# A change to a kernel

A Trainium2 kernel in Tile for eight cores. Each change is traced through the code before it is run; then its result is given, and at the end why.

## The inputs

From the reference program:

~~~python
D_MODEL = 1024
BATCH = 1
SEQ = 1024
DEPTH = 1
N_META = 16
D_MIX = D_MODEL
D_SC = D_MIX // 2
D_CF = D_MIX - D_SC
N_GROUPS_SC = 8
N_GROUPS_CF = 8
SC_WIDTH = 3
CF_WIDTH = 31
D_IN = 3 * D_SC + 2 * D_CF
PEER_HEADS = 8
PEER_N_KEYS = 128
PEER_N_EXPERTS = PEER_N_KEYS * PEER_N_KEYS
PEER_D_KEY = 256
PEER_D_HALF = PEER_D_KEY // 2
PEER_TOPK = 16
PEER_CHUNK = 256
EPS = 1e-6
kernel_name = "hymba_conv_peer_block"
_drawn_inputs = setup_float32
def setup_float32(seed: int = 0) -> dict:
    key = jax.random.key(0)
    ks = jax.random.split(key, 20)
    f32 = jnp.float32
    nrm = lambda k, shape, s: (jax.random.normal(k, shape, f32) * s)
    gain = lambda k, shape: 1.0 + 0.02 * jax.random.normal(k, shape, f32)
    return {
        "x": nrm(ks[0], (BATCH, SEQ, D_MODEL), 1.0),
        "meta_tokens": nrm(ks[1], (N_META, D_MODEL), 1.0),
        "norm_mix_g": gain(ks[2], (DEPTH, D_MODEL)),
        "w_in": nrm(ks[3], (DEPTH, D_MODEL, D_IN), D_MODEL ** -0.5),
        "sc_conv_w": nrm(ks[4], (DEPTH, SC_WIDTH, D_SC), SC_WIDTH ** -0.5),
        "cf_conv_w": nrm(ks[5], (DEPTH, CF_WIDTH, D_CF), CF_WIDTH ** -0.5),
        "cf_conv_b": nrm(ks[6], (DEPTH, D_CF), 0.02),
        "cf_ln_g": gain(ks[7], (DEPTH, D_CF)),
        "cf_ln_b": nrm(ks[8], (DEPTH, D_CF), 0.02),
        "out_norm_g_sc": gain(ks[9], (DEPTH, D_SC)),
        "out_norm_g_cf": gain(ks[10], (DEPTH, D_CF)),
        "w_out": nrm(ks[11], (DEPTH, D_MIX, D_MODEL), D_MIX ** -0.5),
        "norm_ffn_g": gain(ks[12], (DEPTH, D_MODEL)),
        "peer_w_q": nrm(ks[13], (DEPTH, D_MODEL, PEER_HEADS * PEER_D_KEY), D_MODEL ** -0.5),
        "peer_sub_keys": nrm(ks[14], (DEPTH, PEER_HEADS, 2, PEER_N_KEYS, PEER_D_HALF), PEER_D_HALF ** -0.5),
        "peer_u": nrm(ks[15], (DEPTH, PEER_N_EXPERTS, D_MODEL), D_MODEL ** -0.5),
        "peer_v": nrm(ks[16], (DEPTH, PEER_N_EXPERTS, D_MODEL), PEER_HEADS ** -0.5),
        "final_norm_g": gain(ks[17], (D_MODEL,)),
    }
def setup_float32(seed=0):
    import zlib
    import numpy as np
    out = dict(_drawn_inputs(seed))
    spreads = {}
    factors = {'cf_ln_g': 8.695,
     'cf_ln_b': 9.595,
     'out_norm_g_sc': 10.845,
     'out_norm_g_cf': 9.925,
     'norm_ffn_g': 10.172,
     'final_norm_g': 8.335}
    for name, (base, spread) in spreads.items():
        noise = np.random.default_rng([zlib.crc32(name.encode()), seed]).standard_normal(out[name].shape)
        drawn = base * np.exp(spread * noise) if base else spread * noise
        out[name] = __import__('jax').numpy.asarray(drawn.astype(out[name].dtype))
    for name, factor in factors.items():
        out[name] = (out[name] * factor).astype(out[name].dtype)
    return out
def setup_inputs():
    return {k: jnp.asarray(v).astype(jnp.bfloat16) for k, v in setup_float32(0).items()}
~~~

## The kernel

This version passes the check below. Lines that stand in the diff are not repeated here, as marked.

~~~python
from concourse import mybir
import concourse.bass as bass
from concourse.masks import make_identity
from concourse.kernels.custom_comms import mesh
BF = mybir.dt.bfloat16
F32 = mybir.dt.float32
U32 = mybir.dt.uint32
Alu = mybir.AluOpType
Act = mybir.ActivationFunctionType
AX = mybir.AxisListType
CORES = ("core_a", "core_b", "hbm")
G8 = [list(range(8))]
KB = 1024
EPS = 1e-6
NCH = 4
TC = 32
NCAND = 112
def input_shard_spec():
    return {"peer_u": (None, CORES, None), "peer_v": (None, CORES, None)}
def kernel(tc, ins, outs):
# ... lines 21 to 27 stand in the diff
        tc.sbuf_pool(name="big", bufs=1) as big,
        tc.psum_pool(name="psum", bufs=1) as pp,
    ):
        def S(shape, dt, name, bufs=1):
            return sm.tile(shape, dt, name=name, bufs=bufs)
        def B(shape, dt, name, kb):
            return big.tile(shape, dt, name=name, offset=int(kb * KB))
        def MM(name="mm"):
            return pp.tile([128, 512], F32, name=name, tag="mm", bufs=4)
        def TP(name="tp"):
            return pp.tile([128, 8, 128], BF, name=name, tag="tp", bufs=2)
        def CV(name="cv"):
            return pp.tile([128, 512], F32, name=name, tag="cv", bufs=2)
        xo = S([128, 1024], BF, "xo")
        nc.sync.dma_start(out=xo[:], in_=ins["x"][0, bass.ds(pid * 128, 128), :])
        ha = B([32, 1024], BF, "ha", 122)
        hb = B([32, 1024], BF, "hb", 124)
        nc.vector.memset(ha[:], 0.0)
        nc.vector.memset(hb[:], 0.0)
        nc.sync.dma_start(out=ha[:], in_=ins["x"][0, bass.ds((pid * 128 + 992) % 1024, 32), :],
# ... lines 48 to 62 stand in the diff
            nc.sync.dma_start(out=Win[g0][:], in_=ins["w_in"][0, :, g0:g0 + 512].rearrange("(k p) c -> p k c", p=128))
            if i == 1:
                cb = B([1, 512], BF, "cb", 127.5)
                nc.sync.dma_start(out=cb[:], in_=ins["cf_conv_b"][:, :])
                lng = B([128, 512], BF, "lng", 130)
# ... lines 68 to 82 stand in the diff
        mhalf = S([128, 1], F32, "mhalf")
# ... lines 84 to 89 stand in the diff
            nc.vector.tensor_scalar(out=t[p0:p1, :], in0=ms, scalar1=scale, scalar2=eps, op0=Alu.mult, op1=Alu.add)
            nc.gpsimd.tensor_tensor(out=r[p0:p1, :], in0=t[p0:p1, :], in1=mhalf[p0:p1, :], op=Alu.pow)
            return r
        junk = B([128, 1024], F32, "junk", 146)
        ssx = S([128, 1], F32, "ssx")
        nc.scalar.activation(out=junk[:], in_=xo[:], func=Act.Square, accum_out=ssx[:])
        halo = B([32, 1024], BF, "halo", 132)
        nc.vector.tensor_tensor(out=halo[:], in0=ha[:], in1=hb[:], op=Alu.add)
        ssh = S([128, 1], F32, "ssh")
        junk2 = B([32, 1024], F32, "junk2", 142)
        nc.scalar.activation(out=junk2[:], in_=halo[:], func=Act.Square, accum_out=ssh[0:32, :])
# ... lines 101 to 111 stand in the diff
        hn = B([32, 1024], BF, "hn", 136)
        nc.vector.tensor_scalar(out=xn[:], in0=xo[:], scalar1=rx[:], scalar2=None, op0=Alu.mult)
        rh = rstd_of(ssh[0:32, :], 0, 32, "rh", 1.0 / 1024, EPS)
        nc.vector.tensor_scalar(out=hn[:], in0=halo[:], scalar1=rh[0:32, :], scalar2=None, op0=Alu.mult)
        hnT = B([128, 8, 160], BF, "hnT", 138)
        t1 = TP()
        for k in range(8):
            nc.tensor.transpose(t1[:, k, :], xn[:, k * 128:(k + 1) * 128], ident[:])
        nc.vector.tensor_tensor(out=hnT[:, :, 32:160], in0=t1[:],
                                in1=vT[:, 0:8].unsqueeze(2).broadcast_to([128, 8, 128]), op=Alu.mult)
        t2 = TP()
        for k in range(8):
            nc.tensor.transpose(t2[:, k, 0:32], hn[:, k * 128:(k + 1) * 128], ident[0:32, 0:32])
        nc.vector.tensor_tensor(out=hnT[:, :, 0:32], in0=t2[:, :, 0:32],
                                in1=vT[:, 0:8].unsqueeze(2).broadcast_to([128, 8, 32]), op=Alu.mult)
        diag = B([128, 136, 128], BF, "diag", 40)
        dcf = diag[:, 0:124, :].rearrange("p (j c) n -> p j c n", c=4)
        wcf = wT[:, 0:124].rearrange("p (j c) -> p j c", c=4)
        def pool_taps(o, w, n):
# ... lines 131 to 150 stand in the diff
            for k in range(8):
# ... lines 152 to 158 stand in the diff
            pg.append(proj(2048, (2 * half, 2 * half + 1)))
            th.append(B([128, 320], F32, f"th{half}", 146 + 2 * half))
            nc.scalar.activation(out=th[half][:], in_=pg[half][:, 0:320], func=Act.Tanh, scale=0.5)
            act_taps(1 + half)
        act_taps(3)
        dve_taps(0)
        dve_taps(1)
        for half in range(2):
            pa = proj(1536, (2 * half, 2 * half + 1))
# ... lines 168 to 173 stand in the diff
            for j in range(31):
                nc.tensor.matmul(pcf[:, ct * 128:(ct + 1) * 128], lhsT=ucf[:, ct, 2 + j:130 + j], rhs=diag[:, j * 4 + ct, :],
                                 start=False, stop=j == 30)
        bst = S([128, 6], F32, "bst")
        bag = S([128, 2], F32, "bag")
        nc.vector.bn_stats(out=bst[:], in_=pcf[:])
        nc.vector.bn_aggr(out=bag[:], in_=bst[:])
        rln = rstd_of(bag[:, 1:2], 0, 128, "rln", 1.0, EPS)
        z = B([128, 512], F32, "z", 162)
        nc.vector.tensor_scalar(out=z[:], in0=pcf[:], scalar1=bag[:, 0:1], scalar2=rln[:], op0=Alu.subtract, op1=Alu.mult)
        nc.vector.tensor_tensor(out=z[:], in0=z[:], in1=lng[:], op=Alu.mult)
        nc.vector.tensor_tensor(out=z[:], in0=z[:], in1=lnb[:], op=Alu.add)
# ... lines 186 to 200 stand in the diff
        yn = B([128, 1024], BF, "yn", 160)
        nc.scalar.activation(out=tz[:], in_=z[:], func=Act.Square, accum_out=scf[:])
        rcf = rstd_of(scf[:], 0, 128, "rcf", 1.0 / 512, 4 * EPS)
        nc.vector.tensor_scalar(out=yn[:, 512:1024], in0=z[:], scalar1=rcf[:], scalar2=None, op0=Alu.mult)
        pbg = MM("pbg")
        for k in range(8):
            nc.tensor.matmul(pbg[:], lhsT=hnT[:, k, 32:160], rhs=Win[512][:, k, :], start=k == 0, stop=k == 7)
        bgs = B([128, 512], F32, "bgs", 156)
        nc.scalar.copy(out=bgs[:], in_=pbg[:])
# ... lines 210 to 216 stand in the diff
        ssc = S([128, 1], F32, "ssc")
        nc.scalar.activation(out=bgs[:], in_=ysc[:], func=Act.Square, accum_out=ssc[:])
        yT = B([128, 8, 128], BF, "yT", 166)
        def y_T(hf):
            t3 = TP()
            for k in range(4):
                nc.tensor.transpose(t3[:, k, :], yn[:, (4 * hf + k) * 128:(4 * hf + k + 1) * 128], ident[:])
            nc.vector.tensor_tensor(out=yT[:, 4 * hf:4 * hf + 4, :], in0=t3[:, 0:4, :],
                                    in1=vT[:, 8 + 4 * hf:12 + 4 * hf].unsqueeze(2).broadcast_to([128, 4, 128]), op=Alu.mult)
# ... lines 226 to 237 stand in the diff
            for hf in range(2):
                nc.tensor.matmul(ph[hf][:], lhsT=yT[:, k, :], rhs=Wout[:, k, hf * 512:(hf + 1) * 512], start=k == 4, stop=False)
        y_T(0)
        ss2 = S([128, 2], F32, "ss2")
        junk3 = B([128, 1024], F32, "junk3", 146)
        for hf in range(2):
            for k in range(4):
                nc.tensor.matmul(ph[hf][:], lhsT=yT[:, k, :], rhs=Wout[:, k, hf * 512:(hf + 1) * 512], start=False, stop=k == 3)
            nc.vector.tensor_tensor(out=h[:, hf * 512:(hf + 1) * 512], in0=xo[:, hf * 512:(hf + 1) * 512], in1=ph[hf][:], op=Alu.add)
            nc.scalar.activation(out=junk3[:, hf * 512:(hf + 1) * 512], in_=h[:, hf * 512:(hf + 1) * 512], func=Act.Square,
                                 accum_out=ss2[:, hf:hf + 1])
        ss2s = S([128, 1], F32, "ss2s")
        nc.vector.tensor_tensor(out=ss2s[:], in0=ss2[:, 0:1], in1=ss2[:, 1:2], op=Alu.add)
        r2 = rstd_of(ss2s[:], 0, 128, "r2", 1.0 / 1024, EPS)
# ... lines 252 to 270 stand in the diff
            Wq.append(B([128, 8, 512], BF, f"Wq{g}", 8 * g))
# ... lines 272 to 286 stand in the diff
            nc.vector.tensor_copy(out=sel[:, u, u * 16:u * 16 + 16], in_=ident[:, 0:16])
# ... lines 288 to 308 stand in the diff
                f = g * 4 + i
                for k in range(8):
                    nc.tensor.matmul(pq[:, i * 128:(i + 1) * 128], lhsT=Wq[g][:, k, i * 128:(i + 1) * 128], rhs=h2T[:, k, :],
# ... lines 312 to 323 stand in the diff
                sr = S([128, 128], F32, "sr", bufs=2)
                nc.vector.max(out=v[:, hh, sd, 0:8], in_=s[:, f, :])
                nc.vector.match_replace(out=sr[:], in_to_replace=v[:, hh, sd, 0:8], in_values=s[:, f, :], imm_value=-3.0e38)
# ... lines 327 to 335 stand in the diff
                                in1=v[:, :, 1, :].unsqueeze(2).broadcast_to([128, 8, 4, 16]), op=Alu.add)
        nc.vector.tensor_tensor(out=cand[:, :, 64:112].rearrange("p h (i j) -> p h i j", j=4),
                                in0=v[:, :, 0, 4:16].unsqueeze(3).broadcast_to([128, 8, 12, 4]),
                                in1=v[:, :, 1, 0:4].unsqueeze(2).broadcast_to([128, 8, 12, 4]), op=Alu.add)
        vals = S([128, 8, 16], F32, "vals")
        pos = S([128, 8, 16], U32, "pos")
        for hh in range(8):
            cr = S([128, NCAND], F32, "cr", bufs=2)
            nc.vector.max(out=vals[:, hh, 0:8], in_=cand[:, hh, :])
            nc.vector.match_replace(out=cr[:], in_to_replace=vals[:, hh, 0:8], in_values=cand[:, hh, :], imm_value=-3.0e38)
            nc.vector.max(out=vals[:, hh, 8:16], in_=cr[:])
            nc.vector.max_index(out=pos[:, hh, 0:8], in_max=vals[:, hh, 0:8], in_values=cand[:, hh, :])
            nc.vector.max_index(out=pos[:, hh, 8:16], in_max=vals[:, hh, 8:16], in_values=cr[:])
        ex = S([128, 8, 16], F32, "ex")
        nc.vector.tensor_tensor(out=ex[:], in0=vals[:], in1=vals[:, :, 0:1].broadcast_to([128, 8, 16]), op=Alu.subtract)
        nc.scalar.activation(out=ex[:], in_=ex[:], func=Act.Exp)
        zs = S([128, 8], F32, "zs")
        nc.vector.tensor_reduce(out=zs[:], in_=ex[:], axis=AX.X, op=Alu.add)
        nc.vector.reciprocal(out=zs[:], in_=zs[:])
        gat = S([128, 3, 128], BF, "gat")
        nc.vector.tensor_tensor(out=gat[:, 2, :].rearrange("p (a b) -> p a b", b=16), in0=ex[:],
                                in1=zs[:].unsqueeze(2).broadcast_to([128, 8, 16]), op=Alu.mult)
        posf = pos[:].rearrange("p a b -> p (a b)")
        ri = B([128, 4, 128], U32, "ri", 12)
        rf = B([128, 4, 128], F32, "rf", 14)
        ge = S([128, 128], F32, "ge")
        nc.vector.tensor_scalar(out=ri[:, 0, :], in0=posf, scalar1=4, scalar2=None, op0=Alu.logical_shift_right)
        nc.vector.tensor_scalar(out=ri[:, 1, :], in0=posf, scalar1=15, scalar2=None, op0=Alu.bitwise_and)
        nc.vector.tensor_scalar(out=ri[:, 2, :], in0=posf, scalar1=2, scalar2=None, op0=Alu.logical_shift_right)
        nc.vector.tensor_scalar(out=ri[:, 3, :], in0=posf, scalar1=3, scalar2=None, op0=Alu.bitwise_and)
        nc.vector.tensor_scalar(out=ge[:], in0=posf, scalar1=64.0, scalar2=None, op0=Alu.is_ge)
        nc.vector.tensor_copy(out=rf[:], in_=ri[:])
        nc.vector.scalar_tensor_tensor(out=rf[:, 2, :], in0=rf[:, 2, :], scalar=-12.0, in1=rf[:, 0, :], op0=Alu.add, op1=Alu.subtract)
        nc.vector.tensor_tensor(out=rf[:, 3, :], in0=rf[:, 3, :], in1=rf[:, 1, :], op=Alu.subtract)
        nc.vector.tensor_tensor(out=rf[:, 2:4, :], in0=rf[:, 2:4, :], in1=ge[:].unsqueeze(1).broadcast_to([128, 2, 128]), op=Alu.mult)
        rk = S([128, 2, 128], BF, "rk")
        nc.vector.tensor_tensor(out=rk[:], in0=rf[:, 0:2, :], in1=rf[:, 2:4, :], op=Alu.add)
        idf = S([128, 8, 2, 16], BF, "idf")
        nc.vector.tensor_copy(out=idf[:], in_=idx[:])
        for sd in range(2):
            m1 = B([128, 8, 16, 16], BF, f"m1_{sd}", 4 + 4 * sd)
            nc.vector.tensor_tensor(out=m1[:], in0=io16[:].unsqueeze(1).broadcast_to([128, 8, 16, 16]),
                                    in1=rk[:, sd, :].rearrange("p (h k) -> p h k", k=16).unsqueeze(2).broadcast_to([128, 8, 16, 16]),
                                    op=Alu.is_equal)
            nc.vector.tensor_tensor(out=m1[:], in0=m1[:], in1=idf[:, :, sd, :].unsqueeze(3).broadcast_to([128, 8, 16, 16]), op=Alu.mult)
            n = 8
            while n > 1:
# ... lines 383 to 402 stand in the diff
                nc.vector.tensor_tensor(out=Bm[:], in0=ioE[:], in1=gT[:, 1, tk:tk + 16].unsqueeze(1).broadcast_to([128, 128, 16]), op=Alu.is_equal)
                nc.vector.tensor_tensor(out=Am[:], in0=ioE[:], in1=gT[:, 0, tk:tk + 16].unsqueeze(1).broadcast_to([128, 128, 16]), op=Alu.is_equal)
                nc.vector.tensor_tensor(out=Am[:], in0=Am[:], in1=gT[:, 2, tk:tk + 16].unsqueeze(1).broadcast_to([128, 128, 16]), op=Alu.mult)
                for t in range(0, 16, 4):
                    pG = CV("pG")
                    for u in range(4):
                        nc.tensor.matmul(pG[:, u * 128:(u + 1) * 128], lhsT=Bm[:, :, t + u], rhs=Am[:, :, t + u], start=True, stop=True)
                    tt = q * 16 + t
                    nc.scalar.copy(out=send[:, :, :, tt:tt + 4].rearrange("p s e t -> p t (s e)"),
                                   in_=pG[:].rearrange("p (t e) -> p t e", t=4))
            recv = B([128, 8, 16, TC], BF, f"recv{c}", offs[c])
# ... lines 414 to 420 stand in the diff
            for u in range(2):
# ... lines 422 to 428 stand in the diff
            po = [MM("po0"), MM("po1")]
            for b in range(16):
                for hf in range(2):
                    nc.tensor.matmul(po[hf][:], lhsT=Hs[c][:, b, u, :], rhs=V[b // 4][:, b % 4, hf * 512:(hf + 1) * 512],
# ... lines 433 to 467 stand in the diff
            down(c, 1)
# ... lines 469 to 472 stand in the diff
~~~

## The check

Each version is built for the chip and then run in the instruction-level simulator with its race detector on. The run must end, and the outputs must be finite and agree with the reference within bounds. A version can fail by a data race, a semaphore race, a deadlock, NaN or inf, wrong values, a read of memory that it has not written, or a refusal by the build. The simulator fills memory that was never written with NaN and refuses most reads of bytes that still belong to an earlier tile. Tile gives a tile its slot at its first write; tiles of one tag take their slots in the order in which the code first writes them, while other ready work may be reordered; a deadlock over slots is found when the kernel is built. The race detector takes semaphore waits and drains, with what follows from them, as order. Queue order serves between TensorE's matmuls and transposes, except in the row-tile case below; on another engine it does not order a compute instruction's write after an earlier compute instruction's read, whatever the distance. It also counts as data races, when nothing orders them, two engines on one PSUM bank and 32-partition quadrant, reads included; two matmuls from different row tiles of one tiling mode into one bank and quadrant; and two Pool instructions in which different Q7 cores both read or both write the same 16 partitions, the cores being counted from each operand's start partition. A wait on an engine's compute instruction covers its earlier compute instructions. Most reads of SBUF or PSUM bytes last written under another tensor's name are refused, padding included.

## Change 1, to the kernel above

~~~diff
--- before.py
+++ after.py
@@ -21,7 +21,8 @@
     nc = tc.nc
     out = outs[0]
     pid = nc.sync.partition_id()
-    order = {mybir.EngineType.PE, mybir.EngineType.Activation, mybir.EngineType.DVE, mybir.EngineType.SP}
+    order = {mybir.EngineType.PE, mybir.EngineType.Activation, mybir.EngineType.DVE, mybir.EngineType.SP,
+             mybir.EngineType.Pool}
     with (
         tc.manual_schedule(engines=order),
         tc.sbuf_pool(name="small", bufs=1) as sm,
@@ -48,15 +49,13 @@
                           cond=pid > 0, bounds_check="skip_entire_dma")
         nc.sync.dma_start(out=hb[16:32, :], in_=ins["meta_tokens"][:, :],
                           cond=pid < 1, bounds_check="skip_entire_dma")
-        vecs = B([24, 128], BF, "vecs", 126)
-        nc.scalar.dma_start(out=vecs[0:8, :], in_=ins["norm_mix_g"][0].rearrange("(a b) -> a b", b=128))
+        vec1 = B([8, 128], BF, "vec1", 126)
+        nc.scalar.dma_start(out=vec1[:], in_=ins["norm_mix_g"][0].rearrange("(a b) -> a b", b=128))
         cfw = B([124, 128], BF, "cfw", 126.5)
         nc.scalar.dma_start(out=cfw[:], in_=ins["cf_conv_w"][0].rearrange("k (a b) -> (k a) b", b=128))
         scw = B([12, 128], BF, "scw", 127)
         nc.scalar.dma_start(out=scw[:], in_=ins["sc_conv_w"][0].rearrange("k (a b) -> (k a) b", b=128))
-        nc.scalar.dma_start(out=vecs[8:12, :], in_=ins["out_norm_g_sc"][0].rearrange("(a b) -> a b", b=128))
-        nc.scalar.dma_start(out=vecs[12:16, :], in_=ins["out_norm_g_cf"][0].rearrange("(a b) -> a b", b=128))
-        nc.scalar.dma_start(out=vecs[16:24, :], in_=ins["norm_ffn_g"][0].rearrange("(a b) -> a b", b=128))
+        vec2 = B([16, 128], BF, "vec2", 126.25)
         Win = {}
         for i, g0 in enumerate((2048, 1536, 1024, 0, 512)):
             Win[g0] = B([128, 8, 512], BF, f"Win{i}", 8 * i)
@@ -68,15 +67,16 @@
                 lnb = B([128, 512], BF, "lnb", 131)
                 nc.sync.dma_start(out=lng[:], in_=ins["cf_ln_g"][0:1, :].broadcast_to([128, 512]))
                 nc.sync.dma_start(out=lnb[:], in_=ins["cf_ln_b"][0:1, :].broadcast_to([128, 512]))
+                nc.sync.dma_start(out=vec2[0:4, :], in_=ins["out_norm_g_sc"][0].rearrange("(a b) -> a b", b=128))
+                nc.sync.dma_start(out=vec2[4:8, :], in_=ins["out_norm_g_cf"][0].rearrange("(a b) -> a b", b=128))
+                nc.sync.dma_start(out=vec2[8:16, :], in_=ins["norm_ffn_g"][0].rearrange("(a b) -> a b", b=128))
         Wout = B([128, 8, 1024], BF, "Wout", 74)
         nc.sync.dma_start(out=Wout[:, 4:8], in_=ins["w_out"][0, 512:1024, :].rearrange("(k p) c -> p k c", p=128))
         nc.sync.dma_start(out=Wout[:, 0:4], in_=ins["w_out"][0, 0:512, :].rearrange("(k p) c -> p k c", p=128))
-        knat = B([128, 16, 128], BF, "knat", 122)
-        nc.sync.dma_start(out=knat[:], in_=ins["peer_sub_keys"][0].rearrange("h s n d -> n (h s) d"))
         UT = B([128, 16, 8, 128], BF, "UT", 90)
         un = []
         for blk in range(16):
-            un.append(B([128, 1024], BF, f"un{blk}", 170 + 2 * (blk % 4)))
+            un.append(B([128, 1024], BF, f"un{blk}", 2 * blk))
             nc.sync.dma_start(out=un[blk][:], in_=ins["peer_u"][0, blk * 128:(blk + 1) * 128, :])
         ident = S([128, 128], BF, "ident")
         make_identity(nc, ident[:])
@@ -84,6 +84,10 @@
         nc.gpsimd.memset(mhalf[:], -0.5)
         ones1 = S([1, 128], BF, "ones1")
         nc.gpsimd.memset(ones1[:], 1.0)
+        io16 = S([128, 16, 16], BF, "io16")
+        nc.gpsimd.iota(io16[:], pattern=[[1, 16], [0, 16]], base=0, channel_multiplier=0, allow_small_or_imprecise_dtypes=True)
+        ioE = S([128, 128, 16], BF, "ioE")
+        nc.gpsimd.iota(ioE[:], pattern=[[1, 128], [0, 16]], base=0, channel_multiplier=0, allow_small_or_imprecise_dtypes=True)
         def rstd_of(ms, p0, p1, name, scale, eps):
             t = S([128, 1], F32, name + "m")
             r = S([128, 1], F32, name + "r")
@@ -101,11 +105,11 @@
         vT = S([128, 24], F32, "vT")
         wT = S([128, 136], F32, "wT")
         t0 = TP()
-        nc.tensor.transpose(t0[:, 0, 0:24], vecs[:], ident[0:24, 0:24])
+        nc.tensor.transpose(t0[:, 0, 0:8], vec1[:], ident[0:8, 0:8])
         nc.tensor.transpose(t0[:, 1, 0:124], cfw[:], ident[0:124, 0:124])
         nc.tensor.transpose(t0[:, 2, 0:12], scw[:], ident[0:12, 0:12])
         rx = rstd_of(ssx[:], 0, 128, "rx", 1.0 / 1024, EPS)
-        nc.vector.tensor_copy(out=vT[:], in_=t0[:, 0, 0:24])
+        nc.vector.tensor_copy(out=vT[:, 0:8], in_=t0[:, 0, 0:8])
         nc.scalar.mul(out=wT[:, 0:124], in_=t0[:, 1, 0:124], mul=0.5)
         nc.scalar.copy(out=wT[:, 124:136], in_=t0[:, 2, 0:12])
         xn = B([128, 1024], BF, "xn", 134)
@@ -131,20 +135,21 @@
             nc.gpsimd.affine_select(out=o, in_=w.unsqueeze(2).broadcast_to([128, n, 128]), pattern=[[0, n], [1, 128]],
                                     compare_op=Alu.is_equal, fill=0.0, base=0, channel_multiplier=-1)
         for ct in range(4):
-            pool_taps(dcf[:, 0:13, ct, :], wcf[:, 0:13, ct], 13)
+            pool_taps(dcf[:, 0:14, ct, :], wcf[:, 0:14, ct], 14)
         pool_taps(diag[:, 124:136, :], wT[:, 124:136], 12)
         def dve_taps(ct):
-            for j in range(13, 22):
+            for j in range(14, 27):
                 nc.vector.tensor_scalar(out=dcf[:, j, ct, :], in0=ident[:], scalar1=wcf[:, j, ct:ct + 1], scalar2=None, op0=Alu.mult)
         def act_taps(ct):
-            for j in range(22, 31):
+            for j in range(27, 31):
                 nc.scalar.mul(out=dcf[:, j, ct, :], in_=ident[:], mul=wcf[:, j, ct:ct + 1])
-        def proj(col, cts):
+        def proj(col, cts, t0=0):
+            n = 160 - t0
             ps = MM("pj")
             for i, ct in enumerate(cts):
                 for k in range(8):
-                    nc.tensor.matmul(ps[:, i * 160:(i + 1) * 160], lhsT=Win[col][:, k, ct * 128: ct * 128 + 128],
-                                     rhs=hnT[:, k, :], start=k == 0, stop=k == 7)
+                    nc.tensor.matmul(ps[:, i * n:(i + 1) * n], lhsT=Win[col][:, k, ct * 128: ct * 128 + 128],
+                                     rhs=hnT[:, k, t0:], start=k == 0, stop=k == 7)
             return ps
         def load_T(blk, eng):
             t7 = TP()
@@ -152,7 +157,7 @@
                 nc.tensor.transpose(t7[:, k, :], un[blk][:, k * 128:(k + 1) * 128], ident[:])
             (nc.scalar.copy if eng == "a" else nc.vector.tensor_copy)(out=UT[:, blk], in_=t7[:])
         ucf = B([128, 4, 160], BF, "ucf", 141)
-        usc = B([128, 4, 160], BF, "usc", 143)
+        usc = B([128, 4, 130], BF, "usc", 143)
         pg, th = [], []
         act_taps(0)
         for half in range(2):
@@ -168,6 +173,9 @@
             nc.vector.scalar_tensor_tensor(out=ucf[:, 2 * half:2 * half + 2, :].rearrange("p a b -> p (a b)"), in0=th[half][:],
                                            scalar=1.0, in1=pa[:, 0:320], op0=Alu.add, op1=Alu.mult)
             dve_taps(2 + half)
+        t0b = TP()
+        nc.tensor.transpose(t0b[:, 0, 0:16], vec2[:], ident[0:16, 0:16])
+        nc.scalar.copy(out=vT[:, 8:24], in_=t0b[:, 0, 0:16])
         pcf = CV("pcf")
         for ct in range(4):
             nc.tensor.matmul(pcf[:, ct * 128:(ct + 1) * 128], lhsT=ones1[:], rhs=cb[:, ct * 128:(ct + 1) * 128], start=True, stop=False)
@@ -186,15 +194,15 @@
         cgs = []
         for half in range(2):
             cts = (2 * half, 2 * half + 1)
-            pc = proj(1024, cts)
-            cgs.append(B([128, 320], F32, f"cgs{half}", 150 + 2 * half))
-            nc.scalar.copy(out=cgs[half][:], in_=pc[:, 0:320])
-            px = proj(0, cts)
+            pc = proj(1024, cts, 30)
+            cgs.append(B([128, 260], F32, f"cgs{half}", 150 + 2 * half))
+            nc.scalar.copy(out=cgs[half][:], in_=pc[:, 0:260])
+            px = proj(0, cts, 30)
             if half == 0:
                 tz = B([128, 512], F32, "tz", 164)
                 nc.scalar.activation(out=tz[:], in_=z[:], func=Act.Tanh, scale=0.5)
             nc.vector.tensor_tensor(out=usc[:, 2 * half:2 * half + 2, :].rearrange("p a b -> p (a b)"), in0=cgs[half][:],
-                                    in1=px[:, 0:320], op=Alu.mult)
+                                    in1=px[:, 0:260], op=Alu.mult)
             if half == 0:
                 nc.vector.scalar_tensor_tensor(out=z[:], in0=tz[:], scalar=1.0, in1=z[:], op0=Alu.add, op1=Alu.mult)
                 scf = S([128, 1], F32, "scf")
@@ -210,7 +218,7 @@
         psc = CV("psc")
         for ct in range(4):
             for j in range(3):
-                nc.tensor.matmul(psc[:, ct * 128:(ct + 1) * 128], lhsT=usc[:, ct, 30 + j:158 + j],
+                nc.tensor.matmul(psc[:, ct * 128:(ct + 1) * 128], lhsT=usc[:, ct, j:128 + j],
                                  rhs=diag[:, 124 + j * 4 + ct, :], start=j == 0, stop=j == 2)
         ysc = B([128, 512], F32, "ysc", 158)
         nc.vector.tensor_tensor(out=ysc[:], in0=bgs[:], in1=psc[:], op=Alu.mult)
@@ -226,12 +234,6 @@
         y_T(1)
         rsc = rstd_of(ssc[:], 0, 128, "rsc", 1.0 / 512, EPS)
         nc.vector.tensor_scalar(out=yn[:, 0:512], in0=ysc[:], scalar1=rsc[:], scalar2=None, op0=Alu.mult)
-        keysT = B([128, 16, 128], BF, "keysT", 126)
-        for g in range(2):
-            t5 = TP()
-            for f in range(8):
-                nc.tensor.transpose(t5[:, f, :], knat[:, g * 8 + f, :], ident[:])
-            nc.scalar.copy(out=keysT[:, g * 8:g * 8 + 8, :], in_=t5[:])
         h = S([128, 1024], F32, "h")
         ph = [MM("ph0"), MM("ph1")]
         for k in range(4, 8):
@@ -252,19 +254,20 @@
         h2 = B([128, 1024], BF, "h2", 168)
         nc.scalar.mul(out=h2[:, 512:1024], in_=h[:, 512:1024], mul=r2[:])
         nc.vector.tensor_scalar(out=h2[:, 0:512], in0=h[:, 0:512], scalar1=r2[:], scalar2=None, op0=Alu.mult)
-        load_T(0, "a")
-        load_T(1, "a")
+        for blk in range(7):
+            load_T(blk, "a" if blk < 3 else "av"[blk % 2])
         h2T = S([128, 8, 128], BF, "h2T")
         t4 = TP()
         for k in range(8):
             nc.tensor.transpose(t4[:, k, :], h2[:, k * 128:(k + 1) * 128], ident[:])
-        nc.vector.tensor_tensor(out=h2T[:], in0=t4[:], in1=vT[:, 16:24].unsqueeze(2).broadcast_to([128, 8, 128]), op=Alu.mult)
-        hall = B([128, 8, 1024], BF, "hall", 154)
-        with tc.manual_schedule(engines={mybir.EngineType.Pool}):
-            mesh.tile_mesh_allgather_device(tc, hall[:], h2T[:].rearrange("p a b -> p (a b)"), "R p f -> S p R f",
-                                            replica_groups=G8)
-            token = S([1, 1], F32, "token")
-            gate = nc.gpsimd.memset(token[:], 0.0)
+        nc.vector.tensor_tensor(out=h2T[:, 0:6], in0=t4[:, 0:6], in1=vT[:, 16:22].unsqueeze(2).broadcast_to([128, 6, 128]), op=Alu.mult)
+        for k in range(6, 8):
+            nc.scalar.mul(out=h2T[:, k, :], in_=t4[:, k, :], mul=vT[:, 16 + k:17 + k])
+        hall = B([128, 8, 1024], BF, "hall", 40)
+        mesh.tile_mesh_allgather_device(tc, hall[:], h2T[:].rearrange("p a b -> p (a b)"), "R p f -> S p R f",
+                                        replica_groups=G8)
+        token = S([1, 1], F32, "token")
+        gate = nc.gpsimd.memset(token[:], 0.0)
         Wq = []
         V = [None] * 4
         for g in range(4):
@@ -272,15 +275,15 @@
             d = nc.sync.dma_start(out=Wq[g][:], in_=ins["peer_w_q"][0, :, g * 512:(g + 1) * 512].rearrange("(k p) c -> p k c", p=128))
             if g == 0:
                 tc.add_manual_dep(d.ins, gate.ins.name, mybir.DependencyInfo(mybir.DependencyClass.Sync, mybir.DependencyReason.DATA))
-        for g in (1, 2, 3, 0):
+                knat = B([128, 16, 128], BF, "knat", 122)
+                nc.sync.dma_start(out=knat[:], in_=ins["peer_sub_keys"][0].rearrange("h s n d -> n (h s) d"))
+        def load_V(g):
             V[g] = B([128, 4, 1024], BF, f"V{g}", 122 + 8 * g)
             nc.sync.dma_start(out=V[g][:], in_=ins["peer_v"][0, g * 512:(g + 1) * 512, :].rearrange("(b p) d -> p b d", p=128))
+        for g in range(1, 4):
+            load_V(g)
         gfin = S([128, 1024], BF, "gfin")
         nc.sync.dma_start(out=gfin[:], in_=ins["final_norm_g"][:].unsqueeze(0).broadcast_to([128, 1024]))
-        io16 = S([128, 16, 16], BF, "io16")
-        nc.gpsimd.iota(io16[:], pattern=[[1, 16], [0, 16]], base=0, channel_multiplier=0, allow_small_or_imprecise_dtypes=True)
-        ioE = S([128, 128, 16], BF, "ioE")
-        nc.gpsimd.iota(ioE[:], pattern=[[1, 128], [0, 16]], base=0, channel_multiplier=0, allow_small_or_imprecise_dtypes=True)
         sel = S([128, 2, 32], BF, "sel")
         for u in range(2):
             nc.vector.memset(sel[:, u, :], 0.0)
@@ -288,21 +291,28 @@
             for r in range(1, 8):
                 nc.vector.tensor_tensor(out=sel[:, u, u * 16:u * 16 + 16], in0=sel[:, u, u * 16:u * 16 + 16],
                                         in1=ident[:, r * 16:r * 16 + 16], op=Alu.add)
-        for blk in range(2, 16):
+        for blk in range(7, 16):
             load_T(blk, "av"[blk % 2])
-        act = B([128, 16, 8, 128], BF, "act", 40)
+        acts = [B([128, 8, 8, 128], BF, "act0", 56), B([128, 8, 8, 128], BF, "act1", 154)]
         def up(blk, hf):
             pu = MM("pu")
             for k in range(8):
                 nc.tensor.matmul(pu[:], lhsT=UT[:, blk, k, :], rhs=hall[:, 4 * hf:4 * hf + 4, k * 128:(k + 1) * 128],
                                  start=k == 0, stop=k == 7)
-            nc.scalar.activation(out=act[:, blk, 4 * hf:4 * hf + 4, :].rearrange("p a b -> p (a b)"), in_=pu[:],
+            nc.scalar.activation(out=acts[blk // 8][:, blk % 8, 4 * hf:4 * hf + 4, :].rearrange("p a b -> p (a b)"), in_=pu[:],
                                  func=Act.Gelu_apprx_tanh)
         s = B([128, 16, 128], F32, "s", 32)
         v = S([128, 8, 2, 16], F32, "v")
         idx = S([128, 8, 2, 16], U32, "idx")
         up(0, 0)
         up(0, 1)
+        keysT = B([128, 16, 128], BF, "keysT", 126)
+        for g in range(2):
+            t5 = TP()
+            for f in range(8):
+                nc.tensor.transpose(t5[:, f, :], knat[:, g * 8 + f, :], ident[:])
+            nc.scalar.copy(out=keysT[:, g * 8:g * 8 + 8, :], in_=t5[:])
+        nxt = [(b, hf) for b in range(1, 16) for hf in range(2)]
         for g in range(4):
             pq = MM("pq")
             for i in range(4):
@@ -312,12 +322,11 @@
                                      start=k == 0, stop=k == 7)
             qT = S([128, 4, 128], BF, "qT", bufs=2)
             nc.scalar.copy(out=qT[:].rearrange("p a b -> p (a b)"), in_=pq[:])
-            up(1 + g, 0)
+            up(*nxt.pop(0))
             pS = CV("pS")
             for i in range(4):
                 nc.tensor.matmul(pS[:, i * 128:(i + 1) * 128], lhsT=qT[:, i, :], rhs=keysT[:, g * 4 + i, :], start=True, stop=True)
             nc.scalar.copy(out=s[:, g * 4:g * 4 + 4, :].rearrange("p a b -> p (a b)"), in_=pS[:])
-            up(1 + g, 1)
             for i in range(4):
                 f = g * 4 + i
                 hh, sd = f // 2, f % 2
@@ -327,9 +336,9 @@
                 nc.vector.max(out=v[:, hh, sd, 8:16], in_=sr[:])
                 nc.vector.max_index(out=idx[:, hh, sd, 0:8], in_max=v[:, hh, sd, 0:8], in_values=s[:, f, :])
                 nc.vector.max_index(out=idx[:, hh, sd, 8:16], in_max=v[:, hh, sd, 8:16], in_values=sr[:])
-        for blk in range(5, 9):
-            up(blk, 0)
-            up(blk, 1)
+        load_V(0)
+        for _ in range(8):
+            up(*nxt.pop(0))
         cand = B([128, 8, NCAND], F32, "cand", 0)
         nc.vector.tensor_tensor(out=cand[:, :, 0:64].rearrange("p h (i j) -> p h i j", j=16),
                                 in0=v[:, :, 0, 0:4].unsqueeze(3).broadcast_to([128, 8, 4, 16]),
@@ -383,20 +392,21 @@
                 nc.vector.tensor_tensor(out=m1[:, :, 0:n, :], in0=m1[:, :, 0:n, :], in1=m1[:, :, n:2 * n, :], op=Alu.add)
                 n //= 2
             nc.vector.tensor_tensor(out=gat[:, sd, :].rearrange("p (h k) -> p h k", k=16), in0=m1[:, :, 0, :], in1=m1[:, :, 1, :], op=Alu.add)
-        for blk in range(9, 12):
-            up(blk, 0)
-            up(blk, 1)
+        while len(nxt) > 10:
+            up(*nxt.pop(0))
         gT = S([128, 3, 128], BF, "gT")
         t6 = TP()
         for i in range(3):
             nc.tensor.transpose(t6[:, i, :], gat[:, i, :], ident[:])
         nc.vector.tensor_copy(out=gT[:], in_=t6[:, 0:3, :])
         recvs = []
-        offs = [74, 82, 32, 24]
+        offs = [74, 82, 32, 0]
         for c in range(NCH):
-            send = B([128, 8, 16, TC], BF, f"send{c}", 16)
+            send = B([128, 8, 16, TC], BF, f"send{c}", 16 + 8 * (c % 2))
             for q in range(2):
-                up(12 + c, q)
+                up(*nxt.pop(0))
+                if (c, q) in ((0, 1), (2, 0)):
+                    up(*nxt.pop(0))
                 tk = c * TC + q * 16
                 Bm = B([128, 128, 16], BF, f"Bm{c}{q}", 0 + 4 * q)
                 Am = B([128, 128, 16], BF, f"Am{c}{q}", 8 + 4 * q)
@@ -414,7 +424,7 @@
             mesh.tile_mesh_alltoall_device(tc, recv[:].rearrange("p s e t -> p s (e t)"), send[:].rearrange("p s e t -> p s (e t)"),
                                            replica_groups=G8)
             recvs.append(recv)
-        og = B([128, 8, 1024], BF, "og", 154)
+        og = B([128, 8, 1024], BF, "og", 40)
         Hs, s2s, r2s = {}, {}, {}
         def mix(c):
             H = Hs[c] = B([128, 16, 2, 128], BF, f"H{c}", 90 + 8 * (c % 2))
@@ -422,7 +432,7 @@
                 for b in range(0, 16, 8):
                     t_ = c * TC + u * 16
                     nc.vector.tensor_tensor(out=H[:, b:b + 8, u, :].rearrange("p e (r t) -> p e r t", t=16),
-                                            in0=act[:, b:b + 8, :, t_:t_ + 16],
+                                            in0=acts[b // 8][:, :, :, t_:t_ + 16],
                                             in1=recvs[c][:, :, b:b + 8, u * 16:u * 16 + 16].rearrange("p r e t -> p e r t"), op=Alu.mult)
             s2s[c] = B([128, 2, 1024], BF, f"s2_{c}", 114 + 4 * (c % 2))
         def down(c, u):
@@ -433,35 +443,41 @@
                                      start=b == 0, stop=b == 15)
             for hf in range(2):
                 nc.scalar.copy(out=s2s[c][:, u, hf * 512:(hf + 1) * 512], in_=po[hf][:])
-        def reduce(c):
-            r2c = r2s[c] = B([128, 2, 1024], BF, f"r2_{c}", 106 + 4 * (c % 2))
-            mesh.tile_mesh_alltoall_device(tc, r2c[:].rearrange("p a b -> p (a b)"), s2s[c][:].rearrange("p a b -> p (a b)"),
+        def reduce(c, us=(0, 1)):
+            if us[0] == 0:
+                r2s[c] = B([128, 2, 1024], BF, f"r2_{c}", 106 + 4 * (c % 2))
+            r2c = r2s[c][:, us[0]:us[-1] + 1, :].rearrange("p a b -> p (a b)")
+            mesh.tile_mesh_alltoall_device(tc, r2c, s2s[c][:, us[0]:us[-1] + 1, :].rearrange("p a b -> p (a b)"),
                                            "R (S i) f -> S (R i) f", {"i": 16}, replica_groups=G8)
-        def finish(c):
+        def finish(c, us=(0, 1)):
             r2c = r2s[c]
             p0, p1 = c * TC, (c + 1) * TC
-            ssf = S([128, 2], F32, f"ssf{c}")
-            hfin = B([128, 1024], F32, f"hfin{c}", 170)
-            jk = B([128, 512], F32, f"jk{c}", 174)
+            q0, q1 = p0 + 16 * us[0], p0 + 16 * us[-1] + 16
+            n = f"{c}{us[0]}"
+            ssf = S([128, 2], F32, "ssf" + n)
+            hfin = B([128, 1024], F32, "hfin" + n, 170)
+            jk = B([128, 512], F32, "jk" + n, 174)
             for hf in range(2):
                 pr = pp.tile([128, 512], F32, name="pr", tag="tp", bufs=2)
-                for u in range(2):
-                    nc.tensor.matmul(pr[p0:p1, :], lhsT=sel[:, u, :], rhs=r2c[:, u, hf * 512:(hf + 1) * 512], start=u == 0, stop=u == 1)
+                for u in us:
+                    nc.tensor.matmul(pr[p0:p1, :], lhsT=sel[:, u, :], rhs=r2c[:, u, hf * 512:(hf + 1) * 512],
+                                     start=u == us[0], stop=u == us[-1])
                 nc.vector.tensor_tensor(out=hfin[p0:p1, hf * 512:(hf + 1) * 512], in0=h[p0:p1, hf * 512:(hf + 1) * 512],
                                         in1=pr[p0:p1, :], op=Alu.add)
                 nc.scalar.activation(out=jk[p0:p1, :], in_=hfin[p0:p1, hf * 512:(hf + 1) * 512], func=Act.Square,
                                      accum_out=ssf[p0:p1, hf:hf + 1])
-            sst = S([128, 1], F32, f"sst{c}")
+            sst = S([128, 1], F32, "sst" + n)
             nc.vector.tensor_tensor(out=sst[p0:p1, :], in0=ssf[p0:p1, 0:1], in1=ssf[p0:p1, 1:2], op=Alu.add)
-            rf_ = rstd_of(sst[p0:p1, :], p0, p1, f"rfin{c}", 1.0 / 1024, EPS)
-            fo = B([128, 1024], BF, f"fo{c}", 176)
+            rf_ = rstd_of(sst[p0:p1, :], p0, p1, "rfin" + n, 1.0 / 1024, EPS)
+            fo = B([128, 1024], BF, "fo" + n, 176 + 2 * us[0])
             nc.vector.scalar_tensor_tensor(out=fo[p0:p1, :], in0=hfin[p0:p1, :], scalar=rf_[p0:p1, :], in1=gfin[p0:p1, :],
                                            op0=Alu.mult, op1=Alu.mult)
-            mesh.tile_mesh_allgather_device(tc, og[p0:p1], fo[p0:p1, :], "R p f -> S p R f", replica_groups=G8)
-            nc.sync.dma_start(out=out[0].rearrange("(r t) d -> t r d", t=128)[p0:p1], in_=og[p0:p1])
+            mesh.tile_mesh_allgather_device(tc, og[q0:q1], fo[q0:q1, :], "R p f -> S p R f", replica_groups=G8)
+            nc.sync.dma_start(out=out[0].rearrange("(r t) d -> t r d", t=128)[q0:q1], in_=og[q0:q1])
         mix(0)
         mix(1)
-        for c in range(NCH):
+        last = NCH - 1
+        for c in range(last):
             down(c, 0)
             if c > 0:
                 finish(c - 1)
@@ -469,4 +485,10 @@
             reduce(c)
             if c + 2 < NCH:
                 mix(c + 2)
-        finish(NCH - 1)
+        down(last, 0)
+        finish(last - 1)
+        reduce(last, (0,))
+        down(last, 1)
+        reduce(last, (1,))
+        finish(last, (0,))
+        finish(last, (1,))
~~~

### Trace

1. Inventory, in diff order.
- Pool joins `order`; the inner Pool `manual_schedule` goes.
- `vecs` becomes `vec1` (126 KB) and `vec2` (126.25), the latter on SP.
- `un[blk]` moves to `2 * blk`; `knat` and `keysT` move later.
- `io16` and `ioE` move earlier.
- Taps split 14/13/4.
- `proj` gains `t0`; `usc` shrinks to 130 columns.
- `vT[:, 8:24]` is filled from `t0b` (tag tp).
- Seven `load_T` calls precede `t4`; `h2T` is written by two engines.
- `hall` and `og` go to 40; `act` splits into 56 and 154.
- `up` is driven from `nxt`; `load_V(0)` is late.
- `offs[3]` becomes 0; `send` alternates 16/24.
- The last `reduce` and `finish` split by `u`.

2. `vec1`: 256 B, 126–126.25; `vec2`: 126.25–126.5; `cfw` starts at 126.5. No overlap. `vec2` rows 0:4, 4:8 and 8:16 are all written before `transpose(t0b[:, 0, 0:16], vec2[:], ident[0:16, 0:16])`. Old columns 8, 12 and 16 of `vT` map to 8+0, 8+4 and 8+8, so `vT[:, 16:24]` is still the ffn gain. `hnT` uses only `vT[:, 0:8]`, written earlier.

3. Do the `un` loads trample live `Win`? `un0..3` cover 0–8 (Win 2048), 4..7 cover 8–16 (1536), 8..11 cover 16–24 (1024), 12..15 cover 24–32 (col 0). The DMA text precedes the `proj` reads, so each load needs those tiles' release, which covers every accessor. SP is in order and stalls there. Does any earlier PE work need an SP DMA behind them? `Wout`, `cb`, `lng` and `vec2` are ahead; the next SP load is `Wq[0]`. No cycle.

4. `Wq[g]` at 8g lies on `un[4g..4g+3]`. `Wq[0]` needs blocks 0–3, inside the first seven `load_T`; `Wq[1]` needs block 7, and `Wq[3]` block 15, all transposed before `up(0, 0)`. Their data was issued before `Wq`. `knat` (122–126) follows `ha`/`hb`; `keysT` (126–130) follows the vectors and `cb`; `V[0]` (122–130) is issued after the last `keysT` matmul in the text. Closed by release of those tiles.

5. Taps: Pool 0–13, DVE 14–26, ACT 27–30: 31 in all. `act_taps` gets 0, 1, 2, 3; `dve_taps` 0, 1, 2, 3. Every `diag` slice is written.

6. `proj(..., 30)`: n=130, outputs 0:130 and 130:260 in one bank. The second group's start clears bits of a finished group, not its data. `usc` column j now equals old column 30+j; `usc[:, ct, j:128 + j]` ends at 130 for j=2. `cgs` is 1040 B at 150 and 152. Bounds hold.

7. `t4` is 2 KB, one bank, read by DVE (`t4[:, 0:6]`) and ACT (k = 6, 7). Would that be a bank conflict? The Trainium skill's PSUM page makes same bank and quadrant reads by two engines a collision. Tile serializes a same-bank pair of two engines within one tensor, so the ACT reads are ordered behind DVE's. The `h2T` outputs are disjoint, and the `mul` operand is an fp32 `[128,1]`, legal for ACT.

8. Map after the mixer: `hall` 40–56 and `acts[0]` 56–72 lie on `diag` 40–74, last read for `psc`. `acts[1]` 154–170 lies on bgs, ysc, yn, z, tz, yT, h2; all are dead before `up(8, 0)`. `og` at 40 follows the last `hall` read.

9. `nxt` has 30 entries. The g loop takes 4 (26 left), then 8 (18), then down to 10. The c loop takes 8 plus extras at (0,1) and (2,0): exactly 10. First trip `up(1,0)`, last `up(15,1)`; no pop on empty, and both `acts` are full before `mix(0)`.

10. c loop: Bm 0/4, Am 8/12, send 16 (c=0,2) and 24 (c=1,3), 8 KB each, ending at 32. `recv2` takes 32–40 from `s`. `recv3` takes 0–8, under `Bm30` and `Bm31`, whose matmuls precede that exchange in the text; its send data depends on them too. `recv0` and `recv1` sit on `Wout`. No live overlap.

11. Pool in program order, after `make_identity`, the memsets and the iotas: pow for rx and rh, taps, pow rln, rcf, rsc, r2, allgather, gate, four all-to-alls, then the reduces and finishes. Could Pool block on something needing a later Pool instruction? Each pow feeds only later text; identical order on all cores gives matching collectives. The loop does finish(0) before reduce(2), so `r2_2` at 106 finds `r2_0` read. No cycle is visible.

12. Last chunk. `reduce(3,(0,))` creates `r2_3` at 110, after finish(1) read `r2_1`; `(1,)` writes the other half. `s2_3` u=0 is being sent while `down(3,1)` writes u=1: disjoint bytes. `finish(3,(0,))` has start and stop both true with `sel[:, 0, :]`; rows 112–127 receive zeros, are finite and are not sent, since q0:q1 = 96:112. The second pass sends 112:128. `r2c` reads touch only the arrived half. `hfin31` and `jk31` reuse 170 and 174 after release; `fo31` sits at 178–180. Engine operands sliced `p0:p1` all start at partition 96, and the 112 start is DMA only.

13. Space, since big now ends at 180 KB = 184,320 B. Small pool at 32 B granularity: xo 2048, ident 256, ones1 256, mhalf 32, vT 96, wT 544, h 4096, h2T 2048, gfin 2048, io16 512, ioE 4096, sel 128, v+idx 2048, qT 2048, sr 1024, vals+pos 1024, cr 896, ex 512, zs 32, gat 768, ge/rk/idf 1536, gT 768: 26,816. The rstd pairs are 22×32 = 704, statistics and token 288, ssf/sst 320. Total 28,128; sum 212,448 against about 208 KiB (about 212,800). It fits by about 350 B, with the Trainium skill's SBUF page giving 208 only approximately.

14. No fault follows from the printed lines. The riskiest new access is the two-engine read of `t4`, closed by Tile's same-bank serialization within a tensor; the thin space margin and the unseen internals of the collectives come next. The forecast is a pass.

Verdict before the run: it passes the check (chance of passing: 77 in 100).

### Result

The version passed the check.

## Why change 1 passed

A near version deadlocked:

~~~text
concourse.bass_interp.DeadlockException: Deadlock detected!
Tile keysT_946 (needed by I-956, InstTensorCopy from kernel.py::312) is waiting for a slot of tag 'offset=129024 bytes=4096 bufs=1 align_bytes=32' of pool 'big' (bufs=1); live tiles on the bytes of that tag's free slots: V0_808.
If tiles on the same bytes must be live at the same time, give one of them other bytes, for example with offset= or a larger ring window.
Core 0, ins I-966, InstTensorCopy from kernel.py::312 deadlocked waiting for instruction I-956, InstTensorCopy from kernel.py::312 to start in instruction I-966
[cut]
~~~

From that version to this one:

~~~diff
--- before.py
+++ after.py
@@ -278,7 +278,9 @@
                 knat = B([128, 16, 128], BF, "knat", 122)
                 nc.sync.dma_start(out=knat[:], in_=ins["peer_sub_keys"][0].rearrange("h s n d -> n (h s) d"))
-        for g in (1, 2, 3, 0):
+        def load_V(g):
             V[g] = B([128, 4, 1024], BF, f"V{g}", 122 + 8 * g)
             nc.sync.dma_start(out=V[g][:], in_=ins["peer_v"][0, g * 512:(g + 1) * 512, :].rearrange("(b p) d -> p b d", p=128))
+        for g in range(1, 4):
+            load_V(g)
         gfin = S([128, 1024], BF, "gfin")
         nc.sync.dma_start(out=gfin[:], in_=ins["final_norm_g"][:].unsqueeze(0).broadcast_to([128, 1024]))
@@ -335,4 +337,5 @@
                 nc.vector.max_index(out=idx[:, hh, sd, 0:8], in_max=v[:, hh, sd, 0:8], in_values=s[:, f, :])
                 nc.vector.max_index(out=idx[:, hh, sd, 8:16], in_max=v[:, hh, sd, 8:16], in_values=sr[:])
+        load_V(0)
         for _ in range(8):
             up(*nxt.pop(0))
~~~

The place where it could most easily have broken is bytes 126–130 KB. `keysT` sits at offset 126 KB (129024 bytes, as in the message) and `V0` spans 122–130 KB, so the two can never be live together. `V0` stays live until the last `down`. Every `down` needs the routing result, which comes through `s` from the matmuls that read `keysT`.

In the near version `for g in (1, 2, 3, 0):` put the `V0` load before `keysT`. It also lies on `knat` (122–126), so it had to wait for the `knat` transposes. Likely both `t5` groups ran into the two `tp` slots, `knat` was released, and the load took the bytes before the copy I-956 first wrote `keysT`. The message fits: `keysT` waits, and the live tile is `V0_808`. I-956 then cannot start until `V0` is released, and that release depends on I-956.

In this version `load_V(0)` stands after the loop over `g`, whose `pS` matmuls are the last readers of `keysT`. The code now writes `keysT` before `V0`. On the SP queue itself `V0` has moved only behind the `gfin` load, so that queue's order alone does not hold it back. Taking the bytes first would deadlock as before, so the pass shows that `keysT` got its slot first and that `V0` waited for its release. The rule is that a slot is taken at the first write and held until the accessors finish. The first half stands in the check's rules; the message shows a live tile holding its bytes. The near version yields no program, so nothing reaches a chip.

The trace in hindsight. Step 4 decided it: "`V[0]` (122–130) is issued after the last `keysT` matmul in the text". That is the order the near version lacked, though the trace did not spell out the deadlock and step 14 named `t4` as the riskiest access. The recounts hold: `nxt` goes 30, 26, 18, 10, 0; the taps are 14+13+4 = 31; the small pool is 26,816+704+288+320 = 28,128; the total is 212,448, with about 350 B to spare. The pass settles the doubts of steps 7, 11 and 13 for the build and simulator only. Step 11 and the closing doubt of step 14 rested on collectives whose insides are not printed; step 13 took 208 KiB as the limit, which the SBUF page gives only approximately.

To carry over. When a load into hand-placed bytes is moved, list the tiles on those bytes and check that the load's first write is issued after the last read of any tile whose result the loaded tile's own readers need.
